# A change to a kernel

A Trainium2 kernel in raw Bass. Each change is traced through the code before it is run; then its result is given, and at the end why.

## The inputs

From the reference program:

~~~python
D_MODEL = 1024
BATCH = 1
SEQ = 512
DEPTH = 1
D_MIX = D_MODEL
MLSTM_WIDTH = D_MIX // 2
N_MLSTM_HEADS = 4
HEAD_DIM = MLSTM_WIDTH // N_MLSTM_HEADS
POOL_WIDTH = D_MIX - MLSTM_WIDTH
POOL_WINDOWS = (2, 4, 8, 16)
N_POOL_GROUPS = len(POOL_WINDOWS)
POOL_GROUP_DIM = POOL_WIDTH // N_POOL_GROUPS
CONV_WIDTH = 4
CHUNK = 64
D_FF = 2816
EPS = 1e-6
OFF_QK = 0
OFF_V = 2 * MLSTM_WIDTH
OFF_O = 3 * MLSTM_WIDTH
OFF_G = 4 * MLSTM_WIDTH
OFF_P = OFF_G + 2 * N_MLSTM_HEADS
D_IN_PROJ = OFF_P + POOL_WIDTH
kernel_name = "hymba_mlstm_pool_macaron"
_drawn_inputs = setup_inputs
def setup_inputs(seed: int = 0) -> dict:
    key = jax.random.key(seed)
    ks = jax.random.split(key, 24)
    nrm = lambda k, shape, scale: jax.random.normal(k, shape, jnp.float32) * scale
    gain = lambda k, shape: 1.0 + 0.1 * jax.random.normal(k, shape, jnp.float32)
    col_scale = jnp.ones((D_IN_PROJ,), jnp.float32).at[OFF_G:OFF_P].set(0.1)
    w_in = nrm(ks[5], (DEPTH, D_MODEL, D_IN_PROJ), D_MODEL ** -0.5) * col_scale
    b_i = nrm(ks[6], (DEPTH, N_MLSTM_HEADS), 0.1)
    b_f = jnp.linspace(3.0, 6.0, N_MLSTM_HEADS, dtype=jnp.float32)[None, :] + nrm(ks[7], (DEPTH, N_MLSTM_HEADS), 0.1)
    return {
        "x": nrm(ks[0], (BATCH, SEQ, D_MODEL), 1.0),
        "ffn1_norm": gain(ks[1], (DEPTH, D_MODEL)),
        "ffn1_w_gate": nrm(ks[2], (DEPTH, D_MODEL, D_FF), D_MODEL ** -0.5),
        "ffn1_w_up": nrm(ks[3], (DEPTH, D_MODEL, D_FF), D_MODEL ** -0.5),
        "ffn1_w_down": nrm(ks[4], (DEPTH, D_FF, D_MODEL), D_FF ** -0.5),
        "mix_norm": gain(ks[8], (DEPTH, D_MODEL)),
        "w_in": w_in,
        "b_gates": jnp.concatenate([b_i, b_f], axis=-1),
        "conv_w": nrm(ks[9], (DEPTH, CONV_WIDTH, 2 * MLSTM_WIDTH), CONV_WIDTH ** -0.5),
        "conv_b": nrm(ks[10], (DEPTH, 2 * MLSTM_WIDTH), 0.01),
        "mh_norm": gain(ks[11], (DEPTH, MLSTM_WIDTH)),
        "pool_w": nrm(ks[12], (DEPTH, N_POOL_GROUPS, POOL_GROUP_DIM, POOL_GROUP_DIM), POOL_GROUP_DIM ** -0.5),
        "pool_scale": gain(ks[13], (DEPTH, POOL_WIDTH)),
        "w_out": nrm(ks[14], (DEPTH, D_MIX, D_MODEL), D_MIX ** -0.5),
        "ffn2_norm": gain(ks[15], (DEPTH, D_MODEL)),
        "ffn2_w_gate": nrm(ks[16], (DEPTH, D_MODEL, D_FF), D_MODEL ** -0.5),
        "ffn2_w_up": nrm(ks[17], (DEPTH, D_MODEL, D_FF), D_MODEL ** -0.5),
        "ffn2_w_down": nrm(ks[18], (DEPTH, D_FF, D_MODEL), D_FF ** -0.5),
        "final_norm": gain(ks[19], (D_MODEL,)),
    }
def setup_inputs(seed=0):
    import zlib
    import numpy as np
    out = dict(_drawn_inputs(seed))
    spreads = {}
    factors = {'conv_b': 24.57}
    for name, (base, spread) in spreads.items():
        noise = np.random.default_rng([zlib.crc32(name.encode()), seed]).standard_normal(out[name].shape)
        drawn = base * np.exp(spread * noise) if base else spread * noise
        out[name] = __import__('jax').numpy.asarray(drawn.astype(out[name].dtype))
    for name, factor in factors.items():
        out[name] = (out[name] * factor).astype(out[name].dtype)
    return out
~~~

## The kernel

This version passes the check below. Parts that the changes do not touch are left out, as marked.

~~~python
from contextlib import ExitStack
import numpy as np
import concourse.bass as bass
from concourse import mybir
F32 = mybir.dt.float32
F32R = mybir.dt.float32r
I32 = mybir.dt.int32
ALU = mybir.AluOpType
ACT = mybir.ActivationFunctionType
P = 128
T = 512
D = 1024
KD = D // P
FF = 2816
FB = FF // P
HEADS = 4
TB = T // P
EPS = 1e-6
K_SCALE = float(P) ** -0.5
WINDOWS = (2, 4, 8, 16)
MAXWIN = 16
TINY = 1e-37
RSQRT_SEED = float(0x5F3759DF)
UNIT = 8 * P
SLOTS = 4
RAWS = 2
DN_UNITS = 3
# ... lines 28 to 36 stand in the diff
DN2 = UP2 + 2 * FB
N_UNITS = DN2 + DN_UNITS * KD
WARMUPS = 3
STEPS = 12
HSTEPS = STEPS + 3
V_GAIN = 0
V_CONVW = V_GAIN + 4 * KD
V_CONVB = V_CONVW + 4 * KD
V_MH = V_CONVB + KD
# ... lines 46 to 49 left out
V_INV = V_MEAN_H + 1
N_VEC = V_INV + HEADS * MAXWIN
S_OFF = {0: 0, 1: 512, 3: 896, 2: 1024}
S_COLS = 1280
def build_layer(nc, weights, pool_w, x_t, vecs, consts, out):
    ctx = ExitStack()
    with ctx:
        def sb(name, shape, dt=F32):
            return ctx.enter_context(nc.sbuf_tensor(name, shape, dt))
        def sem(name):
            return ctx.enter_context(nc.semaphore(name))
# ... lines 61 to 68 left out
        QK, VB, SC, PO, PW, NM, SEL = 0, 8, 12, 15, 17, 18, 19
        work = sb("work", [P, 5, T])
        arena = sb("arena", [P, 6, T])
        rinv = sb("rinv", [P, T])
        vec = sb("vec", [P, N_VEC])
        ident = sb("ident", [P, P])
        ones = sb("ones", [P, P])
        mask = sb("mask", [P, P])
# ... lines 77 to 79 left out
        tcol = sb("tcol", [P, TB])
        acol = sb("acol", [P, TB])
        qcol = sb("qcol", [P, TB])
        dcol = sb("dcol", [P, TB])
        ccol = sb("ccol", [P, TB * HEADS])
        emcol = sb("emcol", [P, TB * HEADS])
        em2 = sb("em2", [P, TB * HEADS])
        ps = ctx.enter_context(nc.psum_tensor("ps", [P, 8, T], F32))
        gs, us = (work[:, 0], work[:, 1]), (work[:, 2], work[:, 3])
        sq, ssq = (work[:, 2], work[:, 3]), work[:, 4]
        diag = arena[:, 5]
        probs = arena[:, 0:3].rearrange("p a n -> p (a n)")[:, 0:S_COLS]
        r_diag, t1, sqn = arena[:, 3], arena[:, 4], arena[:, 5]
        r_all = (work[:, 4], work[:, 3])
        gate_of = (work[:, 0], work[:, 1])
        pool_u = (work[:, 2], work[:, 0])
        pool_sums = ((work[:, 3], work[:, 4]), (arena[:, 0], arena[:, 1]))
        neg_m = (act_hi[0:HEADS, NM], act_lo[0:HEADS, NM])
        sel = act_hi[0:HEADS, SEL]
        p_hi = act_hi[:, SC:SC + 3].rearrange("p a n -> p (a n)")[:, 0:S_COLS]
# ... lines 100 to 108 stand in the diff
        x_in = [sem(f"x_in{i}") for i in range(KD)]
        first_in = [sem(f"first_in{i}") for i in range(3)]
        vec_in, const_in, pw_in, stored = sem("vec_in"), sem("const_in"), sem("pw_in"), sem("stored")
        first_hi, first_lo = sem("first_hi"), sem("first_lo")
        hi_made, lo_made, unit_used = sem("hi_made"), sem("lo_made"), sem("unit_used")
        x_new, xhi_made, xg_made = sem("x_new"), sem("xhi_made"), sem("xg_made")
# ... lines 115 to 119 left out
        u_made, conv0, conv_step, conv_done = sem("u_made"), sem("conv0"), sem("conv_step"), sem("conv_done")
        qk_silu, qk_hi_made, qk_made = sem("qk_silu"), sem("qk_hi_made"), sem("qk_made")
        g_dve, g_act, cm_made, cols_made = sem("g_dve"), sem("g_act"), sem("cm_made"), sem("cols_made")
# ... lines 123 to 134 left out
        def scalar_of(col):
            return vec[:, col:col + 1]
        def f32(ap):
# ... lines 138 to 150 stand in the diff
                    sp.wait_ge(lo_made, it * RAWS + (j + 1))
                    load(it * RAWS + (RAWS + j), RAWS + j)
            for n in range(RAWS + loops * RAWS, N_UNITS):
                sp.wait_ge(lo_made, n - RAWS + 1)
                load(n, n)
            for d in range(KD):
                sp.wait_ge(y_made, d + 1)
                sp.dma_start(out[d * P:(d + 1) * P, :], x[:, d]).then_inc(stored, 16)
            sp.wait_ge(stored, 16 * KD)
        @block.tensor
        def _(pe):
            def three_passes(acc, hi, lo, m_hi, m_lo, first, last):
                pe.matmul(acc, hi, m_hi, start=first, stop=False)
# ... lines 164 to 168 left out
            def column_block(n, seen, acc, before=None, m_hi=xg_hi, m_lo=xg_lo):
                if seen is not None:
                    pe.wait_ge(lo_made, seen + 1)
                for k in range(KD):
                    if before is not None:
                        before(k)
                    mm = three_passes(acc, *weight(n, k), m_hi[:, k], m_lo[:, k], k == 0, k == KD - 1)
                mm.then_inc(unit_used, 1)
# ... lines 177 to 180 left out
            def mean_columns(stage):
                pe.wait_ge(ssq_made, KD * (stage + 1))
                for tb in range(TB):
                    mm = pe.matmul(ps_rep[:, tb:tb + 1], ssq[:, tb * P:(tb + 1) * P],
                                   scalar_of(V_MEAN_D), start=True, stop=True)
                mm.then_inc(ms_made, 1)
            def replicate(stage):
                pe.wait_ge(diag_made, stage + 1)
                pe.matmul(ps_rep, ones[:], diag, start=True, stop=True).then_inc(rep_made, 1)
            def ffn_up(base, p, stage):
                def step(f, j, first=False):
                    n = base + 2 * j
                    if not first or j >= 2:
                        pe.wait_ge(up_scaled, p * FB + f - 1)
                    if first and j == 0 and stage == 0:
# ... lines 196 to 208 stand in the diff
                    step(it * 2, 2)
                    step(it * 2 + 1, 3)
            def ffn_down(base, p, out_stage):
                def step(d, j):
                    acc = ps[:, 4 + j % 2]
                    pe.wait_ge(ssq_made, d + (KD * (out_stage + 1) - 1))
                    for f in range(FB):
                        n = base + DN_UNITS * j + f // KD
# ... lines 217 to 220 left out
                        if f % KD == 0:
                            pe.wait_ge(lo_made, d * DN_UNITS + (base + f // KD + 1))
                        mm = three_passes(acc, *weight(n, f % KD), act_hi[:, f], act_lo[:, f],
                                          f == 0, f == FB - 1)
                        if f % KD == KD - 1 or f == FB - 1:
                            mm.then_inc(unit_used, 1)
# ... lines 227 to 229 left out
            def mixer():
                def spread(h):
                    bank = ps[:, r_bank[h]]
                    if h >= 1:
                        pe.wait_ge(r_copied, h)
                    if h >= 3:
                        pe.wait_ge(hm_made, h - 2)
                    for part in neg_m:
                        mm = pe.matmul(bank, sel[:, h * P:(h + 1) * P], part, start=part is neg_m[0],
                                       stop=part is neg_m[1])
                    mm.then_inc(r_rep, 1)
                def scores(h):
# ... lines 242 to 247 stand in the diff
                    for S in range(TB):
                        w = T - S * P
                        keys, queries = slice(S * P, (S + 1) * P), slice(S * P, T)
                        mm = three_passes(ps_sc[:, S_OFF[S]:S_OFF[S] + w],
# ... lines 252 to 254 left out
                    mm.then_inc(sc_made, 1)
                def values(h):
                    pe.wait_ge(p_split, h + 1)
                    if h == 0:
                        pe.wait_ge(v_made, TB)
                    else:
                        pe.wait_ge(t1_made, h)
                    for S in range(TB):
                        w = T - S * P
                        v = slice(h * P, (h + 1) * P)
                        at = slice(S_OFF[S], S_OFF[S] + w)
                        mm = three_passes(ps_num[:, S * P:T], act_hi[:, VB + S, v], act_lo[:, VB + S, v],
                                          p_hi[:, at], p_lo[:, at], S == 0, S == TB - 1)
                    for tb in range(TB):
                        for S in range(tb + 1):
                            at = S_OFF[S] + (tb - S) * P
                            for part in (p_hi, p_lo):
                                mm = pe.matmul(ps_col[:, 2 * tb:2 * tb + 2], part[:, at:at + P], ones_r[:, :],
                                               start=(S == 0 and part is p_hi), stop=(S == tb and part is p_lo))
                    mm.then_inc(num_made, 1)
                def head_mean(h):
                    pe.wait_ge(sqn_made, h + 1)
                    pe.wait_ge(hcol_step, HSTEPS * h + 1)
                    for tb in range(TB):
                        mm = pe.matmul(ps_col[:, 8 + tb:9 + tb], sqn[:, tb * P:(tb + 1) * P],
                                       scalar_of(V_MEAN_H), start=True, stop=True)
                    mm.then_inc(ms_h, 1)
                def head_rep(h):
# ... lines 283 to 289 stand in the diff
                    elif 2 <= i < HEADS + 2:
                        pe.wait_ge(o_scaled, i - 1)
# ... lines 292 to 299 stand in the diff
                    if i == 0:
                        pe.wait_ge(pw_made, 1)
                        pe.wait_ge(p_made, HEADS)
                    if i >= 2:
                        pe.wait_ge(pmx_made, i - 1)
                    pe.wait_ge(pool_made, i + 1)
                    at = slice(g * P, (g + 1) * P)
                    three_passes(ps[:, 2 + i % 2], act_hi[:, PW, at], act_lo[:, PW, at],
# ... lines 308 to 334 stand in the diff
                        wh = w_hi[:, n % SLOTS, kk * T:(kk + 1) * T]
                        wl = w_lo[:, n % SLOTS, kk * T:(kk + 1) * T]
                        for tb in range(TB):
                            xh = xg_hi[:, k, tb * P:(tb + 1) * P]
# ... lines 339 to 346 stand in the diff
                    if h + 1 < HEADS:
                        scores(h + 1)
                    if h:
                        head_rep(h - 1)
                    values(h)
# ... lines 352 to 359 stand in the diff
                pool_mix(1)
                def part(d, ks, first=False, last=False):
                    for k in ks:
                        if k >= HEADS:
                            pe.wait_ge(pmx_made, 2 * HEADS - k)
                        mm = three_passes(ps[:, 4 + d], *weight(WO_UNIT + d, k), act_hi[:, QK + k], act_lo[:, QK + k],
                                          first and k == ks[0], last and k == ks[-1])
                    if last:
                        mm.then_inc(unit_used, 1)
                pe.wait_ge(mix_made, HEADS)
                pe.wait_ge(lo_made, WO_UNIT + 1)
                part(0, (0, 1, 2, 3), first=True)
                pool_mix(2)
                part(0, (7, 6))
                pe.wait_ge(lo_made, WO_UNIT + 2)
                part(1, (0, 1, 2, 3, 7, 6), first=True)
                pool_mix(3)
                part(0, (5,))
                part(1, (5,))
                part(0, (4,), last=True)
# ... lines 380 to 387 stand in the diff
                pe.matmul(ps_rep, diag[:, 0:P], diag, start=True, stop=True)
            pe.wait_ge(vec_in, 16)
            pe.wait_ge(const_in, 16 * 3)
            ffn_up(UP1, 0, 0)
            ffn_down(DN1, 0, 0)
            mixer()
            ffn_up(UP2, 1, 2)
            ffn_down(DN2, 1, 2)
            mean_columns(3)
# ... lines 397 to 408 stand in the diff
                    act.wait_ge(unit_used, seen - (SLOTS - 1))
                act.activation(w_hi[:, k % SLOTS], raw[:, k % RAWS], ACT.Copy).then_inc(hi_made, 1)
            def prep_x(d, stage):
                if stage == 0:
                    act.wait_ge(x_in[d], 16)
                else:
                    act.wait_ge(x_new, KD * (stage - 1) + d + 1)
                if stage < 3:
                    act.activation(xg_hi[:, d], x[:, d], ACT.Copy, scale=scalar_of(V_GAIN + stage * KD + d)
                                   ).then_inc(xhi_made, 1)
            def square_x(d, stage):
                n = KD * stage + d
# ... lines 421 to 423 left out
            def ffn_up(base, p):
                def step(f, j):
                    n = base + 2 * j
                    split_hi(n + SLOTS, f * 2 + (base + SLOTS), f + ((base + SLOTS) // 2 + 1))
# ... lines 428 to 435 left out
            def out_blocks(base, per, stage):
                for d in range(KD):
                    for i in range(per):
                        n = base + per * d + SLOTS + i
                        if n < N_UNITS:
                            split_hi(n, n, n // RAWS + 1)
                    prep_x(d, stage)
                    square_x(d, stage)
            def mixer():
                nxt = [MIX + SLOTS]
                def split_next():
                    split_hi(nxt[0], nxt[0], nxt[0] // RAWS + 1)
                    nxt[0] += 1
                split_next()
                act.preload_act_table_set("natural_log_exp_and_others")
                fr = slice(32, 32 + HEADS)
                act.wait_ge(g_dve, 1)
                act.activation(arena[fr, 1], arena[fr, 0], ACT.Abs, bias=vec[fr, V_BG:V_BG + 1]).then_inc(g_act, 1)
                act.wait_ge(g_act, 1)
                act.activation(arena[fr, 1], arena[fr, 1], ACT.Exp, scale=-1.0).then_inc(g_act, 1)
                act.wait_ge(g_act, 2)
                act.activation(arena[fr, 1], arena[fr, 1], ACT.Ln, bias=ones[fr, 0:1]).then_inc(g_act, 1)
                def finish_qk(i):
                    h, is_k = i // 2, i % 2
                    act.wait_ge(conv_done, i + 1)
                    act.activation(work[:, 2 + i % 2], work[:, 2 + i % 2], ACT.Silu).then_inc(qk_silu, 1)
                    act.wait_ge(qk_silu, i + 1)
                    act.activation(act_hi[:, QK + h + HEADS * is_k], work[:, 2 + i % 2], ACT.Copy,
                                   scale=K_SCALE if is_k else 1.0).then_inc(qk_hi_made, 1)
                def copy_r(h):
                    act.wait_ge(r_rep, h + 1)
# ... lines 467 to 486 stand in the diff
                act.activation(act_hi[:, PW], arena[:, 4], ACT.Copy).then_inc(pw_hi_made, 1)
                act.wait_ge(cols_made, 1)
                act.activation(emcol[:], ps[:, 3, 16:32], ACT.Exp, scale=-1.0).then_inc(cols_made, 1)
# ... lines 490 to 492 left out
                def weights_of(h):
                    act.wait_ge(r_copied, h + 1)
                    if h == 0:
                        act.wait_ge(cols_made, 4)
                    else:
                        act.wait_ge(p_split, h)
                    for S in range(TB - 1):
                        act.activation(probs[:, S_OFF[S] + P:S_OFF[S] + T - S * P],
                                       r_all[h % 2][:, (S + 1) * P:T], ACT.Exp,
                                       bias=ccol[:, 4 * S + h:4 * S + h + 1])
                    act.wait_ge(r_diag_made, h + 1)
                    for S in range(TB):
                        ins = act.activation(probs[:, S_OFF[S]:S_OFF[S] + P], r_diag[:, S * P:(S + 1) * P],
                                             ACT.Exp, bias=ccol[:, 4 * S + h:4 * S + h + 1])
# ... lines 507 to 520 left out
                def pool_hi(i):
                    act.wait_ge(pool_done, i + 1)
                    if i >= 2:
                        act.wait_ge(pm_made, i - 1)
                    act.activation(act_hi[:, PO + i % 2], pool_sums[i % 2][(HEADS - i) % 2], ACT.Copy).then_inc(pool_hi_made, 1)
                def pool_mixed_hi(i):
                    g = HEADS - 1 - i
                    act.wait_ge(pm_made, i + 1)
# ... lines 529 to 541 stand in the diff
                for h in range(HEADS):
                    if h:
                        square_num(h - 1)
# ... lines 545 to 550 left out
                    split_next()
# ... lines 552 to 554 left out
                split_next()
                mixed_hi(HEADS - 1)
                split_next()
                pool_hi(0)
# ... lines 559 to 567 stand in the diff
                assert nxt[0] == WO_UNIT + SLOTS
            for i in range(4):
                part = slice(2 * P * i, 2 * P * (i + 1))
                act.wait_ge(first_in[i] if i < 3 else raw_in[0], 16)
                act.activation(w_hi[:, 0, part], raw[:, 0, part], ACT.Copy).then_inc(first_hi if i < 3 else hi_made, 1)
                if i == 0:
                    act.wait_ge(vec_in, 16)
# ... lines 575 to 586 left out
            out_blocks(DN1, DN_UNITS, 1)
            mixer()
            out_blocks(WO_UNIT, 1, 2)
            ffn_up(UP2, 1)
# ... lines 591 to 596 stand in the diff
                if h == 0:
                    pool.wait_ge(cols_made, 1)
                else:
                    pool.wait_ge(e_made, h)
                for S in range(TB):
                    at = slice(S * P, (S + 1) * P)
                    ins = pool.tensor_tensor(r_diag[:, at], r_all[h % 2][:, at], mask[:], ALU.add)
# ... lines 604 to 619 left out
        def _(dve):
# ... lines 621 to 624 left out
            def split_xg(d, stage):
                dve.wait_ge(xhi_made, KD * stage + d + 1)
                dve.scalar_tensor_tensor(xg_lo[:, d], x[:, d], scalar_of(V_GAIN + stage * KD + d),
                                         f32(xg_hi[:, d]), ALU.mult, ALU.subtract).then_inc(xg_made, 1)
            def add_square(d, stage):
                n = KD * stage + d
                dve.wait_ge(sq_made, n + 1)
                if d == 0:
                    dve.wait_ge(ssq_zero, stage + 1)
# ... lines 634 to 636 left out
            def clear_squares(stage):
                if stage:
                    dve.wait_ge(ms_made, stage)
# ... lines 640 to 657 left out
            def inverse_rms(stage):
                base = STEPS * stage
                dve.wait_ge(ms_made, stage + 1)
                dve.tensor_scalar(acol[:], ps_rep[:, 0:TB], EPS, None, ALU.add).then_inc(col_step, 1)
                dve.wait_ge(col_step, base + 1)
# ... lines 663 to 667 left out
            def take_rinv(stage):
                dve.wait_ge(rep_made, stage + 1)
                dve.tensor_copy(rinv[:], ps_rep).then_inc(rinv_made, 1)
                dve.wait_ge(rinv_made, stage + 1)
            def ffn_up(base, p):
                def step(f, j):
                    n = base + 2 * j
                    g, u = gs[j % 2], us[j % 2]
                    G, U = ps[:, 2 * (j % 2)], ps[:, 2 * (j % 2) + 1]
                    dve.wait_ge(unit_used, f * 2 + (base + 2))
                    dve.tensor_tensor(g, G, rinv[:], ALU.mult).then_inc(gate_scaled, 1)
                    dve.tensor_tensor(u, U, rinv[:], ALU.mult).then_inc(up_scaled, 1)
                    split_lo(n + SLOTS, f * 2 + (base + SLOTS))
                    dve.wait_ge(silu_made, f + (p * FB + 1))
                    dve.wait_ge(up_scaled, f + (p * FB + 1))
                    dve.tensor_tensor(u, u, g, ALU.mult).then_inc(prod_made, 1)
                    split_lo(n + SLOTS + 1, f * 2 + (base + SLOTS + 1))
# ... lines 685 to 687 left out
                    dve.tensor_scalar(hi, u, 1.0, None, ALU.mult).then_inc(act_hi_made, 1)
                    dve.wait_ge(act_hi_made, f + (p * FB + 1))
                    dve.tensor_tensor(lo, u, f32(hi), ALU.subtract).then_inc(act_made, 1)
                step(0, 0)
                step(1, 1)
# ... lines 693 to 706 stand in the diff
                    if stage < 3:
                        dve.wait_ge(x_new, KD * (stage - 1) + d + 1)
                        split_xg(d, stage)
                    add_square(d, stage)
            def mixer():
                nxt = [MIX + SLOTS]
                def split_next():
                    split_lo(nxt[0], nxt[0])
                    nxt[0] += 1
# ... lines 716 to 719 left out
                gsc, lf = arena[:, 0], arena[:, 2]
                def gates_in():
                    dve.tensor_tensor(arena[0:36, 0], ps[0:36, 2], rinv[0:36, :], ALU.mult).then_inc(g_dve, 1)
                    dve.wait_ge(g_dve, 1)
                    dve.tensor_scalar(lf[fr], gsc[fr], vec[fr, V_BG:V_BG + 1], 0.0, ALU.add, ALU.min).then_inc(g_dve, 1)
                    dve.tensor_scalar(gsc[R], gsc[R], vec[R, V_BG:V_BG + 1], None, ALU.add).then_inc(g_dve, 1)
                def gates():
# ... lines 727 to 741 left out
                    for h in range(HEADS):
                        dve.tensor_scalar(sel[:, h * P:(h + 1) * P], ones[R, :], ident[R, h:h + 1], None, ALU.mult)
                    dve.tensor_tensor_scan(m, lf[R], gsc[R], 0.0, ALU.add, ALU.max).then_inc(cm_made, 1)
                def taps(i):
                    b = i // 2 + HEADS * (i % 2)
                    u, a = work[:, i % 2], work[:, 2 + i % 2]
                    dve.wait_ge(u_made, i + 1)
                    dve.wait_ge(conv0, i + 1)
                    for back in range(1, 4):
                        ins = dve.scalar_tensor_tensor(a[:, back:T], u[:, 0:T - back],
                                                       scalar_of(V_CONVW + 4 * b + 3 - back), a[:, back:T],
                                                       ALU.mult, ALU.add)
                        if back < 3:
                            ins.then_inc(conv_step, 1)
                            dve.wait_ge(conv_step, 2 * i + back)
                    ins.then_inc(conv_done, 1)
                def qk_lo(i):
                    b = i // 2 + HEADS * (i % 2)
                    dve.wait_ge(qk_hi_made, i + 1)
                    dve.scalar_tensor_tensor(act_lo[:, QK + b], work[:, 2 + i % 2], K_SCALE if i % 2 else 1.0,
# ... lines 762 to 779 stand in the diff
                dve.tensor_copy(ccol[:], ps[:, 3, 0:16]).then_inc(cols_made, 1)
                dve.scalar_tensor_tensor(em2[:], emcol[:], EPS, emcol[:], ALU.mult, ALU.mult).then_inc(cols_made, 1)
                def gate(h):
                    dve.wait_ge(unit_used, O_UNIT + h + 1)
                    dve.tensor_tensor(gate_of[h % 2], ps[:, proj_bank(h)], rinv[:], ALU.mult).then_inc(o_scaled, 1)
                def probs_of(h):
                    dve.wait_ge(sc_made, h + 1)
                    dve.wait_ge(e_made, h + 1)
                    dve.tensor_tensor(probs, probs, ps_sc, ALU.mult).then_inc(p_made, 1)
# ... lines 789 to 792 left out
                def head_scale(h):
# ... lines 794 to 802 left out
                    if h == 0:
                        dve.wait_ge(cols_made, 4)
# ... lines 805 to 809 left out
                    dve.scalar_tensor_tensor(t1, ps_num, scalar_of(V_MH + h), gate_of[h % 2],
                                             ALU.mult, ALU.mult).then_inc(t1_made, 1)
# ... lines 812 to 819 left out
                def mixed(h):
                    dve.wait_ge(h_rep, h + 1)
                    dve.tensor_tensor(t1, t1, ps_rep, ALU.mult).then_inc(hm_made, 1)
# ... lines 823 to 827 left out
                def pool_in(i):
                    dve.wait_ge(unit_used, PL_UNIT + i + 1)
                    dve.tensor_tensor(pool_u[i % 2], ps[:, proj_bank(HEADS + i)], rinv[:], ALU.mult).then_inc(pu_made, 1)
                def pool_mean(i):
# ... lines 832 to 835 left out
                    inv = vec[:, V_INV + MAXWIN * g:V_INV + MAXWIN * (g + 1)]
                    dve.tensor_tensor(dst[:, 0:MAXWIN], s[:, 0:MAXWIN], inv, ALU.mult).then_inc(pool_step, 1)
                    dve.scalar_tensor_tensor(dst[:, MAXWIN:T], s[:, MAXWIN:T], 1.0 / WINDOWS[g], u[:, MAXWIN:T],
                                             ALU.mult, ALU.subtract)
# ... lines 840 to 847 left out
                def pool_mixed_lo(i):
                    g = HEADS - 1 - i
                    dve.wait_ge(pmx_hi, i + 1)
# ... lines 851 to 861 stand in the diff
                                             f32(act_hi[:, VB + tb]), ALU.mult, ALU.subtract).then_inc(v_made, 1)
                split_next()
                for h in range(HEADS):
# ... lines 865 to 869 left out
                    split_next()
# ... lines 871 to 877 left out
                pool_in(0)
                split_next()
                mixed(HEADS - 1)
                mixed_lo(HEADS - 1)
                pool_in(1)
                split_next()
                pool_mean(0)
                pool_lo(0)
                pool_in(2)
                split_next()
# ... lines 888 to 898 stand in the diff
                pool_mixed_lo(3)
                clear_squares(2)
                assert nxt[0] == WO_UNIT + SLOTS
# ... lines 902 to 904 left out
            for i in range(4):
# ... lines 906 to 909 left out
                if i == 0:
                    dve.wait_ge(vec_in, 16)
# ... lines 912 to 916 left out
            dve.wait_ge(const_in, 16 * 3)
# ... lines 918 to 921 left out
                add_square(d, 0)
            split_lo(3, 3)
            inverse_rms(0)
# ... lines 925 to 938 stand in the diff
                dve.scalar_tensor_tensor(x[:, d], x[:, d], scalar_of(V_GAIN + 3 * KD + d), ps_rep,
                                         ALU.mult, ALU.mult).then_inc(y_made, 1)
def _blocks(w):
    rows, cols = w.shape
    return w.reshape(rows // P, P, cols // P, P).transpose(2, 1, 0, 3).reshape(cols // P, P, rows)
def kernel(**inputs):
    import concourse.bacc as bacc
    from concourse.bass_utils import run_bass_kernel_spmd
    a = {k: np.asarray(v) for k, v in inputs.items()}
    def ffn(p):
        gate, up = _blocks(a[p + "_w_gate"][0]), _blocks(a[p + "_w_up"][0])
        yield np.stack([gate, up], 1).reshape(2 * FB, P, UNIT)
        down = np.zeros((KD, P, DN_UNITS, UNIT), np.float32)
        down.reshape(KD, P, DN_UNITS * UNIT)[:, :, :FF] = _blocks(a[p + "_w_down"][0])
        yield down.transpose(0, 2, 1, 3).reshape(DN_UNITS * KD, P, UNIT)
    def mixer():
        w = a["w_in"][0]
        half = D // 2
        gates = np.zeros((D, P), np.float32)
        gates[:, 0:HEADS] = w[:, 4 * half:4 * half + HEADS]
# ... lines 959 to 967 stand in the diff
    weights = np.concatenate([*ffn("ffn1"), *mixer(), *ffn("ffn2")])
    pool_w = a["pool_w"][0].transpose(1, 0, 2).reshape(P, HEADS * P)
    vecs = np.zeros((P, N_VEC), np.float32)
    def columns(at, v):
        vecs[:, at:at + v.size // P] = v.reshape(-1, P).T
    for i, g in enumerate((a["ffn1_norm"][0], a["mix_norm"][0], a["ffn2_norm"][0], a["final_norm"])):
        columns(V_GAIN + KD * i, g)
    vecs[:, V_CONVW:V_CONVB] = a["conv_w"][0].reshape(4, KD, P).transpose(2, 1, 0).reshape(P, 4 * KD)
    columns(V_CONVB, a["conv_b"][0])
    columns(V_MH, a["mh_norm"][0])
    columns(V_PSC, a["pool_scale"][0])
    vecs[0:HEADS, V_BG] = a["b_gates"][0, 0:HEADS]
    vecs[32:32 + HEADS, V_BG] = a["b_gates"][0, HEADS:]
    vecs[:, V_MEAN_D], vecs[:, V_MEAN_H] = 1.0 / D, 1.0 / P
    for g, win in enumerate(WINDOWS):
        at = V_INV + MAXWIN * g
        vecs[:, at:at + MAXWIN] = (1.0 / np.minimum(np.arange(1, MAXWIN + 1), win)).astype(np.float32)
    causal = np.arange(P)[:, None] <= np.arange(P)[None, :]
    consts = np.stack([np.eye(P), np.ones((P, P)), np.where(causal, 0.0, -1e30)]).astype(np.float32)
# ... lines 987 to 994 left out
~~~

## The check

Each version is built for the chip and then run in the instruction-level simulator with its race detector on. The run must end, and the outputs must be finite and agree with the reference within bounds. A version can fail by a data race, a semaphore race, a deadlock, NaN or inf, wrong values, a read of memory that it has not written, or a refusal by the build. The simulator fills memory that was never written with NaN and refuses most reads of bytes that still belong to an earlier tile.

## Change 1, to the kernel above

~~~diff
--- before.py
+++ after.py
@@ -28,9 +28,9 @@
 UP1 = 0
 DN1 = UP1 + 2 * FB
 MIX = DN1 + DN_UNITS * KD
-QK_UNIT = MIX + 1
-V_UNIT = QK_UNIT + 2 * HEADS
-O_UNIT = V_UNIT + 4
+QK_UNIT = [MIX + i for i in (1, 2, 3, 4, 6, 7, 9, 10)]
+V_UNIT = [MIX + i for i in (5, 8, 11, 12)]
+O_UNIT = MIX + 13
 PL_UNIT = O_UNIT + HEADS
 WO_UNIT = PL_UNIT + HEADS
 UP2 = WO_UNIT + KD
@@ -100,9 +100,9 @@
         p_lo = act_lo[:, SC:SC + 3].rearrange("p a n -> p (a n)")[:, 0:S_COLS]
         ps_sc = ps[:, 2:5].rearrange("p a n -> p (a n)")[:, 0:S_COLS]
         ps_num, ps_col, ps_rep = ps[:, 5], ps[:, 6], ps[:, 7]
-        qk_bank = (5, 0, 4, 1)
+        qk_bank = (1, 4, 3)
         v_bank = (5, 6, 7, 0)
-        r_bank = (7, 2, 7, 7)
+        r_bank = (2, 2, 7, 7)
         def proj_bank(i):
             return (1 + i) % 2
         raw_in = [sem(f"raw_in{i}") for i in range(RAWS)]
@@ -138,13 +138,20 @@
             return ap.bitcast(F32)
         @block.sync
         def _(sp):
+            def load_x(d):
+                sp.dma_start(x[:, d], x_t[d * P:(d + 1) * P]).then_inc(x_in[d], 16)
             def load(n, k):
                 sp.dma_start(raw[:, k % RAWS], weights[bass.ds(n, 1)].rearrange("a p n -> p (a n)")
                              ).then_inc(raw_in[k % RAWS], 16)
+            sp.dma_start(vec[:], vecs).then_inc(vec_in, 16)
             for i in range(4):
                 part = slice(2 * P * i, 2 * P * (i + 1))
                 sp.dma_start(raw[:, 0, part], weights[0, :, part]).then_inc(first_in[i] if i < 3 else raw_in[0], 16)
-            load(1, 1)
+                load_x(i)
+            for d in range(4, KD):
+                load_x(d)
+                if d == 5:
+                    load(1, 1)
             loops = (N_UNITS - RAWS) // RAWS
             with sp.Fori(0, loops) as it:
                 for j in range(RAWS):
@@ -196,13 +203,12 @@
                         column_block(n, None, ps[:, 0], first_blocks)
                     elif first and j == 0:
                         column_block(n, base, ps[:, 0], lambda k: pe.wait_ge(xg_made, KD * stage + k + 1))
+                    elif first and j == 1:
+                        column_block(n, base + 2, ps[:, 2], lambda k: mean_columns(stage) if k == 4 else None)
                     else:
                         column_block(n, f * 2 + base, ps[:, 2 * (j % 2)])
-                    if first and j == 1:
-                        replicate(stage)
-                    column_block(n + 1, f * 2 + (base + 1), ps[:, 2 * (j % 2) + 1])
-                    if first and j == 0:
-                        mean_columns(stage)
+                    rep = (lambda k: replicate(stage) if k == 5 else None) if first and j == 1 else None
+                    column_block(n + 1, f * 2 + (base + 1), ps[:, 2 * (j % 2) + 1], rep)
                 step(0, 0, True)
                 step(1, 1, True)
                 with pe.Fori(1, FB // 2) as it:
@@ -242,6 +248,7 @@
                     if h == 0:
                         pe.wait_ge(cols_made, 3)
                         pe.wait_ge(r_copied, 2)
+                        pe.wait_ge(u_made, 2 * HEADS)
                     else:
                         pe.wait_ge(p_made, h)
                     pe.wait_ge(qk_made, 2 * h + 2)
@@ -283,7 +290,7 @@
                     pe.wait_ge(hdiag_made, h + 1)
                     pe.wait_ge(r_copied, min(h + 3, HEADS))
                     pe.matmul(ps_rep, ones[:], diag, start=True, stop=True).then_inc(h_rep, 1)
-                def proj(i, mean_of=None):
+                def proj(i, mean_of=None, rep_of=None):
                     n = O_UNIT + i
                     if i == 1:
                         pe.wait_ge(v_made, TB)
@@ -292,8 +299,10 @@
                     elif i >= HEADS + 2:
                         pe.wait_ge(pu_made, i - 1 - HEADS)
                     def before(k):
-                        if k == 2 and mean_of is not None:
+                        if k == 4 and mean_of is not None:
                             head_mean(mean_of)
+                        if k == 2 and rep_of is not None:
+                            head_rep(rep_of)
                     column_block(n, n, ps[:, proj_bank(i)], before)
                 def pool_mix(i):
                     g = HEADS - 1 - i
@@ -308,27 +317,19 @@
                                  act_hi[:, PO + i % 2], act_lo[:, PO + i % 2], True, True).then_inc(pm_made, 1)
                 column_block(MIX, MIX, ps[:, 2], lambda k: pe.wait_ge(xg_made, KD + k + 1))
                 mean_columns(1)
-                for i in range(2 * HEADS):
-                    n = QK_UNIT + i
-                    if i >= 4:
-                        pe.wait_ge(u_made, i - 3)
-                    column_block(n, n, ps[:, qk_bank[i % 4]])
-                    if i == 0:
-                        replicate(1)
-                    if i == 5:
-                        pe.wait_ge(cm_made, 1)
-                        spread(0)
-                spread(1)
-                for what in range(2):
-                    rows = arena[0:HEADS, 1 if what == 0 else 3]
-                    for tb in range(TB):
-                        at = 4 * (4 * what + tb)
-                        mm = pe.matmul(ps[:, 3, at:at + 4], rows[:, tb * P:(tb + 1) * P],
-                                       ident[0:HEADS, 0:HEADS], start=True, stop=True)
-                mm.then_inc(cols_made, 1)
-                pe.wait_ge(u_made, 6)
-                for i in range(4):
-                    n = V_UNIT + i
+                for n in range(MIX + 1, O_UNIT):
+                    if n in QK_UNIT:
+                        i = QK_UNIT.index(n)
+                        if i >= 3:
+                            pe.wait_ge(u_made, i - 2)
+                        column_block(n, n, ps[:, qk_bank[i % 3]])
+                        if i == 0:
+                            replicate(1)
+                        if i == 5:
+                            pe.wait_ge(cm_made, 1)
+                            spread(0)
+                        continue
+                    i = V_UNIT.index(n)
                     pe.wait_ge(lo_made, n + 1)
                     for kk in range(2):
                         k = 2 * i + kk
@@ -339,8 +340,17 @@
                             xl = xg_lo[:, k, tb * P:(tb + 1) * P]
                             mm = three_passes(ps[:, v_bank[tb]], xh, xl, wh, wl, k == 0, k == KD - 1)
                     mm.then_inc(unit_used, 1)
-                    if i == 0:
-                        pe.wait_ge(u_made, 8)
+                    if i == 1:
+                        pe.wait_ge(u_made, 6)
+                        for what in range(2):
+                            rows = arena[0:HEADS, 1 if what == 0 else 3]
+                            for tb in range(TB):
+                                at = 4 * (4 * what + tb)
+                                mm = pe.transpose(ps[:, 3, at:at + 4], rows[:, tb * P:(tb + 1) * P],
+                                                  ident[0:HEADS, 0:HEADS])
+                        mm.then_inc(cols_made, 1)
+                        spread(1)
+                    if i == 2:
                         scores(0)
                 for h in range(HEADS):
                     proj(h, h - 1 if h else None)
@@ -352,8 +362,7 @@
                     if h + 2 < HEADS:
                         spread(h + 2)
                 proj(4, HEADS - 1)
-                head_rep(HEADS - 1)
-                proj(5)
+                proj(5, rep_of=HEADS - 1)
                 proj(6)
                 pool_mix(0)
                 proj(7)
@@ -380,8 +389,9 @@
                 part(1, (4,), last=True)
                 for d in range(2, KD):
                     n = WO_UNIT + d
-                    pe.wait_ge(x_new, KD + d - 1)
-                    column_block(n, n, ps[:, 4 + d % 2],
+                    if d >= 4:
+                        pe.wait_ge(x_new, KD + d - 3)
+                    column_block(n, n, ps[:, 4 + d % 4],
                                  m_hi=act_hi[:, QK:QK + KD], m_lo=act_lo[:, QK:QK + KD])
             pe.wait_ge(ones_made, 1)
             for _ in range(WARMUPS):
@@ -397,12 +407,7 @@
             replicate(3)
         @block.scalar
         def _(act):
-            act.dma_start(vec[:], vecs).then_inc(vec_in, 16)
-            for d in range(KD):
-                act.dma_start(x[:, d], x_t[d * P:(d + 1) * P]).then_inc(x_in[d], 16)
-            for i, t in enumerate((ident, ones, mask)):
-                act.dma_start(t[:], consts[i]).then_inc(const_in, 16)
-            act.dma_start(arena[:, 4], pool_w).then_inc(pw_in, 16)
+            act.preload_act_table_set("silu_and_others")
             def split_hi(k, seen, loads, first=False):
                 act.wait_ge(raw_in[k % RAWS], loads * 16)
                 if not first:
@@ -467,20 +472,23 @@
                     if h >= 2:
                         act.wait_ge(r_diag_made, h - 1)
                     act.activation(r_all[h % 2], ps[:, r_bank[h]], ACT.Copy).then_inc(r_copied, 1)
-                for i in range(2 * HEADS):
-                    act.wait_ge(u_made, i + 1)
-                    if i >= 2:
-                        act.wait_ge(qk_made, i - 1)
-                    b = i // 2 + HEADS * (i % 2)
-                    act.activation(work[:, 2 + i % 2], work[:, i % 2], ACT.Identity,
-                                   bias=scalar_of(V_CONVB + b), scale=scalar_of(V_CONVW + 4 * b + 3)
-                                   ).then_inc(conv0, 1)
+                pending = None
+                for n in range(MIX + 1, O_UNIT - 1):
+                    if n in QK_UNIT:
+                        i = QK_UNIT.index(n)
+                        act.wait_ge(u_made, i + 1)
+                        if i >= 2:
+                            act.wait_ge(qk_made, i - 1)
+                        b = i // 2 + HEADS * (i % 2)
+                        act.activation(work[:, 2 + i % 2], work[:, i % 2], ACT.Identity,
+                                       bias=scalar_of(V_CONVB + b), scale=scalar_of(V_CONVW + 4 * b + 3)
+                                       ).then_inc(conv0, 1)
                     split_next()
-                    if i:
-                        finish_qk(i - 1)
-                    if i == 6:
+                    if pending is not None:
+                        finish_qk(pending)
+                    pending = i if n in QK_UNIT else None
+                    if n == QK_UNIT[6]:
                         copy_r(0)
-                finish_qk(2 * HEADS - 1)
                 act.wait_ge(qk_made, 2 * HEADS)
                 copy_r(1)
                 act.wait_ge(pw_in, 16)
@@ -529,13 +537,10 @@
                     act.activation(act_hi[:, QK + HEADS + g], ps[:, 2 + i % 2], ACT.Copy,
                                    scale=scalar_of(V_PSC + g)).then_inc(pmx_hi, 1)
                 weights_of(0)
-                split_next()
                 probs_hi(0)
                 weights_of(1)
-                split_next()
-                split_next()
                 for tb in range(TB):
-                    act.wait_ge(unit_used, V_UNIT + 4)
+                    act.wait_ge(unit_used, V_UNIT[3] + 1)
                     act.activation(act_hi[:, VB + tb], ps[:, v_bank[tb]], ACT.Copy, scale=rcol[:, tb:tb + 1]
                                    ).then_inc(v_hi_made, 1)
                 split_next()
@@ -559,9 +564,9 @@
                 split_next()
                 pool_hi(1)
                 pool_mixed_hi(0)
+                pool_hi(2)
                 split_next()
                 pool_mixed_hi(1)
-                pool_hi(2)
                 pool_hi(3)
                 pool_mixed_hi(2)
                 pool_mixed_hi(3)
@@ -591,6 +596,9 @@
             out_blocks(DN2, DN_UNITS, 3)
         @block.gpsimd
         def _(pool):
+            for i, t in enumerate((ident, ones, mask)):
+                pool.dma_start(t[:], consts[i]).then_inc(const_in, 16)
+            pool.dma_start(arena[:, 4], pool_w).then_inc(pw_in, 16)
             pool.wait_ge(const_in, 16 * 3)
             for h in range(HEADS):
                 pool.wait_ge(r_copied, h + 1)
@@ -693,14 +701,14 @@
                 with dve.Fori(1, FB // 2) as it:
                     step(it * 2, 2)
                     step(it * 2 + 1, 3)
-            def out_blocks(base, per, stage, factor):
+            def out_blocks(base, per, stage, factor, banks):
                 for d in range(KD):
                     n = base + per * d
                     for i in range(per - 1):
                         if n + SLOTS + i < N_UNITS:
                             split_lo(n + SLOTS + i, n + SLOTS + i)
                     dve.wait_ge(unit_used, n + per)
-                    dve.scalar_tensor_tensor(x[:, d], ps[:, 4 + d % 2], factor, x[:, d],
+                    dve.scalar_tensor_tensor(x[:, d], ps[:, 4 + d % banks], factor, x[:, d],
                                              ALU.mult, ALU.add).then_inc(x_new, 1)
                     if n + SLOTS + per - 1 < N_UNITS:
                         split_lo(n + SLOTS + per - 1, n + SLOTS + per - 1)
@@ -762,18 +770,20 @@
                                              f32(act_hi[:, QK + b]), ALU.mult, ALU.subtract).then_inc(qk_made, 1)
                 gates_in()
                 split_next()
-                for i in range(2 * HEADS):
-                    dve.wait_ge(unit_used, QK_UNIT + i + 1)
-                    dve.tensor_tensor(work[:, i % 2], ps[:, qk_bank[i % 4]], rinv[:], ALU.mult).then_inc(u_made, 1)
-                    if i:
-                        taps(i - 1)
+                pending = None
+                for n in range(MIX + 1, O_UNIT - 1):
+                    dve.wait_ge(unit_used, n + 1)
+                    if n in QK_UNIT:
+                        i = QK_UNIT.index(n)
+                        dve.tensor_tensor(work[:, i % 2], ps[:, qk_bank[i % 3]], rinv[:], ALU.mult).then_inc(u_made, 1)
+                    if pending is not None:
+                        taps(pending)
                     split_next()
-                    if i:
-                        qk_lo(i - 1)
-                    if i == 2:
+                    if pending is not None:
+                        qk_lo(pending)
+                    pending = i if n in QK_UNIT else None
+                    if n == V_UNIT[0]:
                         gates()
-                taps(2 * HEADS - 1)
-                qk_lo(2 * HEADS - 1)
                 dve.wait_ge(pw_hi_made, 1)
                 dve.tensor_tensor(act_lo[:, PW], arena[:, 4], f32(act_hi[:, PW]), ALU.subtract).then_inc(pw_made, 1)
                 dve.wait_ge(cols_made, 2)
@@ -851,11 +861,8 @@
                     dve.scalar_tensor_tensor(act_lo[:, QK + HEADS + g], ps[:, 2 + i % 2], scalar_of(V_PSC + g),
                                              f32(act_hi[:, QK + HEADS + g]), ALU.mult, ALU.subtract
                                              ).then_inc(pmx_made, 1)
-                split_next()
                 probs_of(0)
                 probs_lo(0)
-                split_next()
-                split_next()
                 for tb in range(TB):
                     dve.wait_ge(v_hi_made, tb + 1)
                     dve.scalar_tensor_tensor(act_lo[:, VB + tb], ps[:, v_bank[tb]], rcol[:, tb:tb + 1],
@@ -888,11 +895,11 @@
                 pool_mean(1)
                 pool_lo(1)
                 pool_mixed_lo(0)
-                pool_in(3)
-                split_next()
-                pool_mixed_lo(1)
                 pool_mean(2)
                 pool_lo(2)
+                pool_in(3)
+                split_next()
+                pool_mixed_lo(1)
                 pool_mean(3)
                 pool_lo(3)
                 pool_mixed_lo(2)
@@ -925,14 +932,14 @@
             take_rinv(0)
             clear_squares(1)
             ffn_up(UP1, 0)
-            out_blocks(DN1, DN_UNITS, 1, 0.5)
+            out_blocks(DN1, DN_UNITS, 1, 0.5, 2)
             mixer()
-            out_blocks(WO_UNIT, 1, 2, 1.0)
+            out_blocks(WO_UNIT, 1, 2, 1.0, 4)
             inverse_rms(2)
             take_rinv(2)
             clear_squares(3)
             ffn_up(UP2, 1)
-            out_blocks(DN2, DN_UNITS, 3, 0.5)
+            out_blocks(DN2, DN_UNITS, 3, 0.5, 2)
             inverse_rms(3)
             dve.wait_ge(rep_made, 4)
             for d in range(KD):
@@ -959,9 +966,10 @@
         gates[:, 32:32 + HEADS] = w[:, 4 * half + HEADS:4 * half + 2 * HEADS]
         yield _blocks(gates)
         q, k = _blocks(w[:, 0:half]), _blocks(w[:, half:2 * half])
-        yield np.stack([q, k], 1).reshape(2 * HEADS, P, UNIT)
-        v = w[:, 2 * half:3 * half].reshape(4, 2, P, half)
-        yield v.transpose(0, 2, 1, 3).reshape(4, P, UNIT)
+        qk = np.stack([q, k], 1).reshape(2 * HEADS, P, UNIT)
+        v = w[:, 2 * half:3 * half].reshape(4, 2, P, half).transpose(0, 2, 1, 3).reshape(4, P, UNIT)
+        place = {n: qk[i] for i, n in enumerate(QK_UNIT)} | {n: v[i] for i, n in enumerate(V_UNIT)}
+        yield np.stack([place[n] for n in sorted(place)])
         yield _blocks(w[:, 3 * half:4 * half])
         yield _blocks(w[:, 4 * half + 2 * HEADS:])[::-1]
         yield _blocks(a["w_out"][0])
~~~

### Trace

1. Hunks in order.
 - Constants: QK units become MIX+1,2,3,4,6,7,9,10. V units become MIX+5,8,11,12. O_UNIT is MIX+13, as before.
 - Banks: `qk_bank` becomes (1,4,3), `r_bank` becomes (2,2,7,7). `v_bank` stays (5,6,7,0).
 - SP: takes the vec and x loads, with `load(1, 1)` after x block 5.
 - PE ffn_up: `mean_columns` moves into unit base+2 at k=4, `replicate` into unit base+3 at k=5.
 - scores: adds `pe.wait_ge(u_made, 2 * HEADS)`.
 - proj: head_mean at k=4, and a new `rep_of` at k=2.
 - PE mixer: one loop over MIX+1..MIX+12. Columns go through `pe.transpose`, then `spread(1)`, after V index 1; `scores(0)` after V index 2.
 - Tail: head_rep(3) goes inside proj(5). Output blocks rotate over four banks.
 - ACT: DMAs leave and a table preload arrives. The conv loop runs n = MIX+1..MIX+11 with `pending`, and `copy_r(0)` at `QK_UNIT[6]`. Some split_next calls are gone, and pool_hi(2) moves earlier.
 - GpSimd: takes the const and pool_w loads.
 - DVE: out_blocks takes `banks`. The mixer loop mirrors ACT, with gates at `V_UNIT[0]`, and the pool order changes.
 - Host: weights are stacked in the new order.

2. Startup loads. Does anything read vec, x, or the consts before arrival? `pe.wait_ge(vec_in, 16)`, `pe.wait_ge(const_in, 16 * 3)`, `act.wait_ge(x_in[d], 16)` and GpSimd's own `pool.wait_ge(const_in, 16 * 3)` name the same semaphores and totals: three DMAs of 16 give 48. `load(1, 1)` fills raw slot 1 under raw_in[1], and the Fori loads follow it on SP. The issuing engine does not matter to these waits.

3. ffn_up, stage 0. Step 1 has n = 2: `column_block(n, base + 2, ps[:, 2], ...)` waits lo_made 3, the same value as f*2+base with f=1. At k=4 mean_columns waits ssq_made 8. DVE runs its add_square calls, then `split_lo(3, 3)`, then `inverse_rms(0)`. Unit 3 on PE waits lo_made 4 and only then, at k=5, diag_made. Nothing on DVE before inverse_rms needs unit 3 consumed: slot 3 is fresh. The inserted matmuls write bank 7, while the open groups are in banks 2 and 3, so `start=True` clears no bits of theirs. Closed.

4. Slot counting in the mixer loop. Before the loop both ACT and DVE call split_next for MIX+4. In iteration n the split is k = n+4, and `seen - (SLOTS - 1)` asks unit_used n+1, meaning unit n finished. The last iteration, MIX+11, splits MIX+15. PE increments for MIX+11 before `scores(0)`, so that split does not depend on scores. The three extra splits equal the three removed after the loop (one plus two). Counts agree.

5. Banks early in the loop. Units MIX+1,2,3 use banks 1,4,3. Bank 4's last reader, the ffn_down x update, is behind the xg_made waits of unit MIX. Unit MIX+4 (i=3) waits u_made 1 before reusing bank 1. Unit MIX+5 (V index 0) starts groups in 5,6,7,0. Bank 7 held the replicated rms; was it read? u_made 1 comes from a DVE product with rinv, after take_rinv, so yes. MIX+6 (i=4) waits u_made 2 for bank 4, MIX+7 (i=5) waits u_made 3 for bank 3. The open V groups in 5,6,7,0 are not touched by spread(0) or spread(1), both now in bank 2. This closes the bank question up to MIX+8.

6. spread(0) at i=5, unit MIX+7: `pe.wait_ge(cm_made, 1)`. DVE runs gates at the end of iteration MIX+5, whose wait is unit_used MIX+6, already reached. The gates body is partly left out; the printed scan ends it with the cm_made increment. Bank 2 was read in gates_in, ahead of that on DVE. Good: r_rep becomes 1.

7. Unit MIX+8 is V index 1. PE finishes the block and increments unit_used to MIX+9, then `pe.wait_ge(u_made, 6)`: DVE makes u_made 6 in iteration MIX+7 from unit_used MIX+8. Reached. Bank 3 is free of i=5. The transposes take [4,128] rows with a 4x4 identity into [128,4] fp32, a legal PE form. Then `spread(1)` runs, still inside the MIX+8 iteration.

8. What does spread(1) wait on? `if h >= 1: pe.wait_ge(r_copied, h)` asks r_copied 1. The only printed increment is in copy_r: `act.activation(r_all[h % 2], ps[:, r_bank[h]], ACT.Copy).then_inc(r_copied, 1)`. Where does ACT call copy_r(0)? `if n == QK_UNIT[6]:`. Index 6 of (1,2,3,4,6,7,9,10) is 9, so iteration MIX+9.

9. That iteration starts on ACT with i = 6: `act.wait_ge(u_made, i + 1)`, that is u_made 7. DVE increments u_made to 7 in its own iteration MIX+9, after `dve.wait_ge(unit_used, n + 1)` = MIX+10. unit_used MIX+10 is the increment of PE's column block MIX+9.

10. PE issues block MIX+9 only after spread(1) in iteration MIX+8, and its waits stand in program order. The chain is: PE at r_copied 1 → ACT at u_made 7 → DVE at unit_used MIX+10 → PE. Could ACT reach copy_r(0) earlier? Iteration MIX+8 does split MIX+12 and finish_qk(5), with no copy. Is there another r_copied source? GpSimd only waits on it. In the old order spread(1) followed all eight QK blocks, so copy_r(0) at i == 6 could run; here V index 1 comes one unit before QK index 6. The cycle is closed and does not depend on timing.

11. Remaining places, briefly. `scores(0)` waits cover banks 2, 3, 4 through r_copied 2, cols_made 3 and u_made 8. Four-bank output blocks with `x_new >= KD + d - 3` protect the bank of block d-4. On the host, `place` is sorted by unit number, matching both lists. None of these is met before step 10.

12. Weighing: the wait cycle is certain on every schedule, and no earlier race or illegal operand was found. The forecast is a hang in the mixer: PE stuck at spread(1) on r_copied, ACT on u_made 7, DVE on unit_used for unit MIX+9.

Verdict before the run: it deadlocks (chance of passing: 3 in 100).

### Result

The version deadlocked.

~~~text
DeadlockException: Deadlock detected!
simulate(): machine quiescent with 12 timeline(s) still parked — deadlock:
  Core 0: PE waits for ACT, ACT waits for DVE, DVE waits for PE.
  The program has branches, so an instruction said to be still to come may never run.
  Core 0: PE is stuck at I-964 (Matmult, kernel.py:244): r_copied (Sem155) is 0 and must be >= 1. ACT I-2637 (Activation, kernel.py:474) would add 1, but comes 4 instructions after I-2631, where ACT is stuck; 3 more instructions would add to it.
  Core 0: ACT is stuck at I-2631 (EventSemaphore, just before kernel.py:483): u_made (Sem139) is 6 and must be >= 7. DVE I-3523 (TensorTensor, kernel.py:778) would add 1, but DVE is stuck at it; 1 more instruction would add to it.
  Core 0: DVE is stuck at I-3523 (TensorTensor, kernel.py:778): unit_used (Sem121) is 77 and must be >= 78. PE I-991 (Matmult, kernel.py:172) would add 1, but comes 26 instructions after I-964, where PE is stuck; 39 more instructions would add to it.
  Core 0: SP is stuck at I-4201 (FusedRegOps, just before kerne
~~~

## Trying a fix

Step 10 found this cycle: PE at r_copied 0 of 1, ACT at u_made 6 of 7, DVE at unit_used 77 of 78. Line `if n == QK_UNIT[6]:` places `copy_r(0)` too late; the copy must follow `finish_qk(5)` at `V_UNIT[1]`, keeping `spread(1)` early.

~~~diff
--- before.py
+++ after.py
@@ -488,5 +488,5 @@
                         finish_qk(pending)
                     pending = i if n in QK_UNIT else None
-                    if n == QK_UNIT[6]:
+                    if n == V_UNIT[1]:
                         copy_r(0)
                 act.wait_ge(qk_made, 2 * HEADS)
~~~

In iteration MIX+8 ACT needs only unit MIX+8 finished, taps(5) and r_rep 1, all supplied before PE's wait in spread(1). The copy fills work[:, 4], which the printed convolution code leaves alone. GpSimd may start r_diag earlier, but cols_made 1 still guards arena row 3. copy_r(1) follows the loop and frees scores(0). The risk is an untested fault in the later reordered pool or output blocks, or in left-out lines. Chance of passing: 84 in 100.

The patched version passed the check.

The run confirms that the patch cures the wait cycle in the simulator; the patched version was not run on a chip. It adds no wait and gives up no part of the change. "the copy must follow `finish_qk(5)`" is too strong: `copy_r(0)` waits on r_rep 1, and the `MIX + 7` trip, `QK_UNIT[5]`, also supplies that in time. "needs only" omits `act.wait_ge(raw_in[k % RAWS], loads * 16)`, which no instruction behind `spread(1)` holds up.

## Why change 1 failed

The deciding rule comes from the code: each queue meets its waits in its own order, so an increment that lies behind a wait depending on it never comes. Before the change `spread(1)` stood after all eight QK blocks, so `copy_r(0)` at `i == 6` could run. A chip would hang too, since the Trainium skill's page on debugging hangs names unsatisfiable semaphore waits as a cause.

The trace in hindsight. The forecast was right, and steps 8 to 10 decided it. Step 6 rested on the partly left-out body of `gates`; the result settles it, because PE stands past `pe.wait_ge(cm_made, 1)` at `spread(1)`. Step 8 rested on the printed increments of r_copied only; the message names that same ACT instruction as the one that would add. The failing run never reached `scores(0)` or the mixer's four-bank output blocks of step 11. The patched version keeps both and passed, so they are clean there in the simulator.

To carry over. When a change moves a waiting instruction earlier in one engine's stream, find the place in the other engine's stream that makes the awaited increment, and check that no wait up to that place needs, directly or through a third engine, anything the first engine issues after the moved instruction.
